# Re-timing of the gate-weight steps, the buffer initialisation of the attention section and the first output splits in the hybrid step kernel

A Trainium2 kernel in raw Bass, reviewed for correctness before it was run.

## The reference

~~~python
import jax, jax.numpy as jnp
from jax import lax
import numpy as np
D_MODEL = 1024
BATCH = 1
SEQ = 1024
DEPTH = 1
DEC_BATCH = 8
DEC_SEQ = 4
PAST_LEN = 8192
PAGE_SIZE = 128
N_BRANCH = 4
BRANCH_W = D_MODEL // 2
CONV_A_W = 3
A_GROUPS = 8
RET_HEADS = 4
RET_DK = BRANCH_W // RET_HEADS
RET_DV = BRANCH_W // RET_HEADS
ROPE_BASE = 10000.0
CONV_C_W = 31
C_GROUPS = 8
ML_HEADS = 4
ML_DK = BRANCH_W // ML_HEADS
CHUNK = 128
EPS = 1e-6
N_IN = 16 * BRANCH_W + 2 * ML_HEADS + N_BRANCH * D_MODEL
kernel_name = "hybrid_gated_parallel_conv_retnet_conformer_mlstm_step"
def _split_points():
    W = BRANCH_W
    sizes = [W] * 4 + [W] * 4 + [2 * W, W] + [W] * 5 + [ML_HEADS, ML_HEADS]
    return [int(v) for v in np.cumsum(sizes)]
def rmsnorm(x, g):
    xf = x.astype(jnp.float32)
    y = xf * lax.rsqrt(jnp.mean(xf * xf, axis=-1, keepdims=True) + EPS)
    return (y * g.astype(jnp.float32)).astype(x.dtype)
def layernorm(x, g, b):
    xf = x.astype(jnp.float32)
    mu = jnp.mean(xf, axis=-1, keepdims=True)
    var = jnp.mean(jnp.square(xf - mu), axis=-1, keepdims=True)
    y = (xf - mu) * lax.rsqrt(var + EPS) * g.astype(jnp.float32) + b.astype(jnp.float32)
    return y.astype(x.dtype)
def head_norm(y, g):
    yf = y.astype(jnp.float32)
    mu = jnp.mean(yf, axis=-1, keepdims=True)
    var = jnp.mean(jnp.square(yf - mu), axis=-1, keepdims=True)
    yn = ((yf - mu) * lax.rsqrt(var + EPS)).reshape(*y.shape[:-2], -1)
    return yn * g.astype(jnp.float32)
def causal_dwconv(u, buf, w):
    width = w.shape[0]
    ext = jnp.concatenate([buf.astype(u.dtype), u], axis=1)
    y = lax.conv_general_dilated(ext, w[:, None, :].astype(u.dtype), window_strides=(1,),
                                 padding="VALID", dimension_numbers=("NWC", "WIO", "NWC"),
                                 feature_group_count=u.shape[-1])
    return y, ext[:, ext.shape[1] - (width - 1):]
def rotary(x, pos):
    d = x.shape[-1]
    inv = ROPE_BASE ** (-jnp.arange(0, d, 2, dtype=jnp.float32) / d)
    ang = pos.astype(jnp.float32)[:, None] * inv[None, :]
    cos = jnp.cos(ang)[None, :, None, :]
    sin = jnp.sin(ang)[None, :, None, :]
    xf = x.astype(jnp.float32)
    x1, x2 = xf[..., : d // 2], xf[..., d // 2:]
    return jnp.concatenate([x1 * cos - x2 * sin, x1 * sin + x2 * cos], axis=-1).astype(x.dtype)
def _chunk_len(T):
    return CHUNK if T % CHUNK == 0 else T
def _to_chunks(a, L):
    b, T = a.shape[0], a.shape[1]
    return a.reshape(b, T // L, L, *a.shape[2:]).swapaxes(0, 1).astype(jnp.float32)
def retention_chunked(q, k, v, S0):
    bsz, T, H, _ = q.shape
    L = _chunk_len(T)
    log_g = jnp.log1p(-(2.0 ** (-5.0 - jnp.arange(H, dtype=jnp.float32))))
    idx = jnp.arange(L, dtype=jnp.float32)
    diff = idx[:, None] - idx[None, :]
    decay = jnp.where(diff >= 0, jnp.exp(jnp.maximum(diff, 0.0)[None] * log_g[:, None, None]), 0.0)
    q_dec = jnp.exp((idx[:, None] + 1.0) * log_g[None, :])
    k_dec = jnp.exp((L - 1.0 - idx)[:, None] * log_g[None, :])
    c_dec = jnp.exp(L * log_g)
    def step(S, inp):
        qc, kc, vc = inp
        sc = jnp.einsum('blhd,bshd->bhls', qc, kc) * decay[None]
        intra = jnp.einsum('bhls,bshe->blhe', sc, vc)
        inter = jnp.einsum('blhd,bhde->blhe', qc, S) * q_dec[None, :, :, None]
        S_new = S * c_dec[None, :, None, None] + jnp.einsum('bshd,bshe->bhde', kc * k_dec[None, :, :, None], vc)
        return S_new, intra + inter
    S, out = lax.scan(step, S0.astype(jnp.float32), (_to_chunks(q, L), _to_chunks(k, L), _to_chunks(v, L)))
    return out.swapaxes(0, 1).reshape(bsz, T, H, -1), S
def mlstm_chunked(q, k, v, i_pre, f_pre, C0, n0, m0):
    bsz, T, H, _ = q.shape
    L = _chunk_len(T)
    causal = jnp.tril(jnp.ones((L, L), dtype=bool))
    def step(carry, inp):
        C, n, m = carry
        qc, kc, vc, ic, fc = inp
        F = jnp.cumsum(jax.nn.log_sigmoid(fc), axis=1).transpose(0, 2, 1)
        ig = ic.transpose(0, 2, 1)
        logw = jnp.where(causal, F[..., :, None] - F[..., None, :] + ig[..., None, :], -jnp.inf)
        b = F + m[..., None]
        m_t = jnp.maximum(jnp.max(logw, axis=-1), b)
        wts = jnp.exp(logw - m_t[..., None])
        inter = jnp.exp(b - m_t)
        s = jnp.einsum('blhd,bshd->bhls', qc, kc) * wts
        num = jnp.einsum('bhls,bshe->bhle', s, vc) + jnp.einsum('blhd,bhde->bhle', qc, C) * inter[..., None]
        den = jnp.sum(s, axis=-1) + jnp.einsum('blhd,bhd->bhl', qc, n) * inter
        h = num / jnp.maximum(jnp.abs(den), jnp.exp(-m_t))[..., None]
        F_last = F[..., -1]
        g = F_last[..., None] - F + ig
        m_new = jnp.maximum(F_last + m, jnp.max(g, axis=-1))
        ws = jnp.exp(g - m_new[..., None])
        dec = jnp.exp(F_last + m - m_new)
        C_new = C * dec[..., None, None] + jnp.einsum('bhs,bshd,bshe->bhde', ws, kc, vc)
        n_new = n * dec[..., None] + jnp.einsum('bhs,bshd->bhd', ws, kc)
        return (C_new, n_new, m_new), h.transpose(0, 2, 1, 3)
    carry0 = (C0.astype(jnp.float32), n0.astype(jnp.float32), m0.astype(jnp.float32))
    xs = (_to_chunks(q, L), _to_chunks(k, L), _to_chunks(v, L), _to_chunks(i_pre, L), _to_chunks(f_pre, L))
    (C, n, m), h = lax.scan(step, carry0, xs)
    return h.swapaxes(0, 1).reshape(bsz, T, H, -1), C, n, m
def hybrid_layer(x, pos, buf_a, s_ret, buf_c, c_ml, n_ml, m_ml,
                 norm_g, w_in, conv_a_w, conv_c_w, conv_c_b, ln_c_g, ln_c_b,
                 ret_gn_g, ml_gn_g, ml_gate_b, w_br, w_out):
    bsz, T, _ = x.shape
    dt = x.dtype
    h = rmsnorm(x, norm_g)
    p = jnp.einsum('btd,dn->btn', h, w_in)
    (a_b, a_c, a_u, a_z, r_q, r_k, r_v, r_z, c_glu, c_z,
     m_q, m_k, m_v, m_o, m_z, m_i, m_f, g_all) = jnp.split(p, _split_points(), axis=-1)
    def heads(t, n):
        return t.reshape(bsz, T, n, -1)
    conv_a, new_buf_a = causal_dwconv(a_c * a_u, buf_a, conv_a_w)
    o_a = jax.nn.silu(a_z) * (a_b * conv_a)
    rq = rotary(heads(r_q, RET_HEADS), pos)
    rk = rotary(heads(r_k, RET_HEADS), pos) * (RET_DK ** -0.5)
    ret, new_s_ret = retention_chunked(rq, rk, heads(r_v, RET_HEADS), s_ret)
    o_r = jax.nn.silu(r_z) * head_norm(ret, ret_gn_g).astype(dt)
    glu_v, glu_g = jnp.split(c_glu, 2, axis=-1)
    conv_c, new_buf_c = causal_dwconv(glu_v * jax.nn.sigmoid(glu_g), buf_c, conv_c_w)
    conv_c = conv_c + conv_c_b.astype(dt)
    o_c = jax.nn.silu(c_z) * jax.nn.silu(layernorm(conv_c, ln_c_g, ln_c_b))
    i_pre = m_i + ml_gate_b[:ML_HEADS]
    f_pre = m_f + ml_gate_b[ML_HEADS:]
    hm, new_c, new_n, new_m = mlstm_chunked(heads(m_q, ML_HEADS), heads(m_k, ML_HEADS) * (ML_DK ** -0.5),
                                           heads(m_v, ML_HEADS), i_pre, f_pre, c_ml, n_ml, m_ml)
    hm = jax.nn.sigmoid(heads(m_o, ML_HEADS).astype(jnp.float32)) * hm
    o_m = jax.nn.silu(m_z) * head_norm(hm, ml_gn_g).astype(dt)
    branches = jnp.stack([o_a, o_r, o_c, o_m], axis=2)
    proj = jnp.einsum('btnw,nwd->btnd', branches, w_br)
    gates = jax.nn.sigmoid(g_all.reshape(bsz, T, N_BRANCH, D_MODEL))
    y = jnp.einsum('btd,de->bte', jnp.sum(gates * proj, axis=2), w_out)
    states = (new_buf_a.astype(dt), new_s_ret.astype(dt), new_buf_c.astype(dt),
              new_c.astype(dt), new_n.astype(dt), new_m.astype(dt))
    return x + y, states
def setup_inputs(seed: int = 0) -> dict:
    key = jax.random.key(seed)
    ks = jax.random.split(key, 24)
    W = BRANCH_W
    f32 = jnp.float32
    def nrm(k, shape, s):
        return jax.random.normal(k, shape, f32) * s
    return {
        "x_prompt": nrm(ks[0], (BATCH, SEQ, D_MODEL), 1.0),
        "x_sample": nrm(ks[1], (DEC_BATCH, DEC_SEQ, D_MODEL), 1.0),
        "state_conv_a": nrm(ks[2], (DEPTH, DEC_BATCH, CONV_A_W - 1, W), 1.0),
        "state_ret": nrm(ks[3], (DEPTH, DEC_BATCH, RET_HEADS, RET_DK, RET_DV), 0.1),
        "state_conv_c": nrm(ks[4], (DEPTH, DEC_BATCH, CONV_C_W - 1, W), 1.0),
        "state_mlstm_C": nrm(ks[5], (DEPTH, DEC_BATCH, ML_HEADS, ML_DK, ML_DK), 0.1),
        "state_mlstm_n": nrm(ks[6], (DEPTH, DEC_BATCH, ML_HEADS, ML_DK), 0.1),
        "state_mlstm_m": nrm(ks[7], (DEPTH, DEC_BATCH, ML_HEADS), 1.0),
        "norm_g": 1.0 + nrm(ks[8], (DEPTH, D_MODEL), 0.05),
        "w_in": nrm(ks[9], (DEPTH, D_MODEL, N_IN), D_MODEL ** -0.5),
        "conv_a_w": nrm(ks[10], (DEPTH, CONV_A_W, W), CONV_A_W ** -0.5),
        "conv_c_w": nrm(ks[11], (DEPTH, CONV_C_W, W), CONV_C_W ** -0.5),
        "conv_c_b": nrm(ks[12], (DEPTH, W), 0.02),
        "ln_c_g": 1.0 + nrm(ks[13], (DEPTH, W), 0.05),
        "ln_c_b": nrm(ks[14], (DEPTH, W), 0.02),
        "ret_gn_g": 1.0 + nrm(ks[15], (DEPTH, W), 0.05),
        "ml_gn_g": 1.0 + nrm(ks[16], (DEPTH, W), 0.05),
        "ml_gate_b": jnp.concatenate([nrm(ks[17], (DEPTH, ML_HEADS), 0.1),
                                      jnp.linspace(3.0, 6.0, ML_HEADS, dtype=f32)[None, :]
                                      + nrm(ks[18], (DEPTH, ML_HEADS), 0.1)], axis=-1),
        "w_br": nrm(ks[19], (DEPTH, N_BRANCH, W, D_MODEL), W ** -0.5),
        "w_out": nrm(ks[20], (DEPTH, D_MODEL, D_MODEL), D_MODEL ** -0.5),
        "final_g": 1.0 + nrm(ks[21], (D_MODEL,), 0.05),
    }
def reference(x_prompt, x_sample, state_conv_a, state_ret, state_conv_c, state_mlstm_C,
              state_mlstm_n, state_mlstm_m, norm_g, w_in, conv_a_w, conv_c_w, conv_c_b,
              ln_c_g, ln_c_b, ret_gn_g, ml_gn_g, ml_gate_b, w_br, w_out, final_g):
    W = BRANCH_W
    dt = x_prompt.dtype
    bp, tp = x_prompt.shape[0], x_prompt.shape[1]
    pos_p = jnp.arange(tp, dtype=jnp.int32)
    pos_s = PAST_LEN + jnp.arange(x_sample.shape[1], dtype=jnp.int32)
    z_buf_a = jnp.zeros((bp, CONV_A_W - 1, W), dt)
    z_ret = jnp.zeros((bp, RET_HEADS, RET_DK, RET_DV), jnp.float32)
    z_buf_c = jnp.zeros((bp, CONV_C_W - 1, W), dt)
    z_c = jnp.zeros((bp, ML_HEADS, ML_DK, ML_DK), jnp.float32)
    z_n = jnp.zeros((bp, ML_HEADS, ML_DK), jnp.float32)
    z_m = jnp.zeros((bp, ML_HEADS), jnp.float32)
    hp, hs = x_prompt, x_sample
    new_p = [[] for _ in range(6)]
    new_s = [[] for _ in range(6)]
    for l in range(DEPTH):
        wl = (norm_g[l], w_in[l], conv_a_w[l], conv_c_w[l], conv_c_b[l], ln_c_g[l], ln_c_b[l],
              ret_gn_g[l], ml_gn_g[l], ml_gate_b[l], w_br[l], w_out[l])
        hp, st_p = hybrid_layer(hp, pos_p, z_buf_a, z_ret, z_buf_c, z_c, z_n, z_m, *wl)
        hs, st_s = hybrid_layer(hs, pos_s, state_conv_a[l], state_ret[l], state_conv_c[l],
                                state_mlstm_C[l], state_mlstm_n[l], state_mlstm_m[l], *wl)
        for j in range(6):
            new_p[j].append(st_p[j])
            new_s[j].append(st_s[j])
    y_prompt = rmsnorm(hp, final_g)
    y_sample = rmsnorm(hs, final_g)
    sp = [jnp.stack(a, axis=0) for a in new_p]
    ss = [jnp.stack(a, axis=0) for a in new_s]
    return (y_prompt, y_sample, sp[0], ss[0], sp[1], ss[1], sp[2], ss[2],
            sp[3], ss[3], sp[4], ss[4], sp[5], ss[5])
_drawn_inputs = setup_inputs
def setup_inputs(seed=0):
    import zlib
    import numpy as np
    out = dict(_drawn_inputs(seed))
    spreads = {}
    factors = {'conv_c_b': 8.0, 'ln_c_g': 5.531, 'ln_c_b': 32.543, 'ret_gn_g': 4.073, 'ml_gn_g': 3.991}
    for name, (base, spread) in spreads.items():
        noise = np.random.default_rng([zlib.crc32(name.encode()), seed]).standard_normal(out[name].shape)
        drawn = base * np.exp(spread * noise) if base else spread * noise
        out[name] = __import__('jax').numpy.asarray(drawn.astype(out[name].dtype))
    for name, factor in factors.items():
        out[name] = (out[name] * factor).astype(out[name].dtype)
    return out
~~~

## The kernel before

This version passed the check below.

Parts that the change does not touch are left out, as marked.

~~~python
from contextlib import ExitStack
import concourse.bass as bass
from concourse import mybir
F32 = mybir.dt.float32
F32R = mybir.dt.float32r
ALU = mybir.AluOpType
ACT = mybir.ActivationFunctionType
P = 128
D = 1024
KD = D // P
TP, NB, TS = 1024, 8, 4
NS = NB * TS
T = TP + NS
BLK = T // 3
W = 512
HEADS = 4
CH = TP // P
EPS = 1e-6
KSCALE = float(P) ** -0.5
CW, AW = 31, 3
EXTW = TP + CW - 1 + NB * (TS + CW - 1)
CUEW = TP + AW - 1 + NB * (TS + AW - 1)
RING = 2
BANKS = 6
KP = 3
V_CW, V_AW, V_CB, V_LG, V_LB, V_RG, V_MG = 0, 31, 34, 35, 36, 37, 38
NV = 39
C_ID = 0
C_INT, C_WS, C_INTS, C_WSS, C_DEC, C_DECS, C_BM = 128, 132, 136, 140, 144, 148, 152
C1 = 160
C_TRI, C_MSK, C_TRIS, C_MSKS = 0, 128, 256, 288
C2 = 320
def make_plan():
    units, splits, plan = [], [], []
    def split_of(src, dst):
        splits.append((src, dst))
    def unit(kind, src, *info):
        units.append((kind, info, len(splits)))
        split_of(src, ("ring", len(units) - 1))
    def phase(group, tasks):
        first, at = len(units), 0
        for g in group:
            unit(*g)
        blocks = [(u, b) for u in range(first, len(units)) for b in range(3)]
        if not first:
            blocks[:6] = [(u, b) for b in range(3) for u in range(2)]
        for u, b in blocks:
            for half in range(2):
                plan.append(("blk", u, b, half))
                if b == 2 and half:
                    plan.append(("next",))
                plan.extend(tasks.pop(at, ()))
                at += 1
        for more in sorted(tasks):
            plan.extend(tasks[more])
    def spread(steps, start, stride):
        out = {}
        for i, s in enumerate(steps):
            out.setdefault(int(start + i * stride), []).extend(s)
        return out
    def attention(hd):
        t = [[("a", hd, 0)]]
        t += [[("b", hd, c - 1), ("a", hd, c)] for c in range(1, CH)]
        t += [[("b", hd, CH - 1), ("as", hd)], [("bs1", hd), ("pn", hd)], [("bs2", hd)],
              [("pr", hd)], [], [("pt", hd, 0)], [("pt", hd, 1)]]
        return t
    def cols(base, h):
        return ("wa", (base + h * P) // P)
    def mlstm(h):
        return [("mq", cols(5632, h), h), ("mk", cols(6144, h), h), ("mv", cols(6656, h), h), ("mo", cols(7168, h), h)]
    def ret(h):
        return [("rq", cols(2048, h), h + 4), ("rk", cols(2560, h), h + 4), ("rv", cols(3072, h), h + 4)]
    def z(hd):
        return [("z", cols(7680, hd) if hd < 4 else cols(3584, hd - 4), hd)]
    def glu(g):
        return [("cv", cols(4096, g), g), ("cg", cols(4608, g), g)]
    def branch_a(g):
        return [("ac", cols(512, g), g), ("au", cols(1024, g), g), ("ab", cols(0, g), g), ("az", cols(1536, g), g)]
    def project(n, order):
        group = []
        for j in range(KD):
            group += [("g", ("wg", n * KD + j), order, j), ("p", ("wb", n * KD + j), order, j)]
        return group
    gates = {10: [("m1",)], 11: [("m2",)], 14: [("m3",)], 15: [("m4",)], 19: [("m5",)], 22: [("m6",)], 24: [("m7",)]}
    for at, steps in spread([[("mw", i)] for i in range(CH)] + [[("mws",)]], 26, 1.15).items():
        gates[at] = steps
    phase([("if", ("wi", 0))] + mlstm(0) + z(0), gates)
    def late(group, late_unit):
        return group[:2] + late_unit + group[2:]
    for h in range(1, 4):
        if h == 1:
            phase(mlstm(1), spread(attention(0), 0, 1.65))
        else:
            phase(late(mlstm(h), z(h - 1)), spread(attention(h - 1), 0, 2.05))
    p = project(3, 0)
    phase(late(ret(0), z(3)) + p[:1], spread(attention(3), 0, 1.9))
    phase(p[1:], {})
    for h in range(1, 4):
        steps = attention(h + 3)
        tasks = spread(steps[:6], 0, 2)
        tasks.update(spread(steps[6:], 12, 1.3))
        phase(late(ret(h), z(h + 3)), tasks)
    p = project(1, 1)
    phase(late(glu(0), z(7)) + p[:1], spread(attention(7), 0, 1.5))
    phase(p[1:], {})
    def taps(g):
        return [[("tap0", g), ("tap", g, 1)]] + [[("tap", g, k)] for k in range(2, CW)]
    for g in range(1, 4):
        phase(glu(g) + branch_a(g - 1), spread(taps(g - 1), 0, 1.15))
    tasks = spread(taps(3), 0, 1.3)
    for b in range(3):
        tasks[42 + 14 * b] = [("ln0", b)]
        tasks[46 + 14 * b] = [("ln1", b)]
        tasks[50 + 14 * b] = [("ln2", b)]
    for g in range(4):
        tasks[86 + 5 * g] = [("ln3", g)]
    phase(branch_a(3) + project(0, 2), tasks)
    phase([("cz", cols(5120, g), g) for g in range(4)], {})
    body = len(plan)
    phase(project(2, 3), {})
    cut = len(splits)
    tail, n = plan[body:], 0
    del plan[body:]
    extra = []
    for s in tail:
        plan.append(s)
        if s == ("next",):
            n += 1
            if 2 <= n and len(extra) < 5:
                extra.append(n)
                plan.append(("extra", len(extra) - 1))
    last = len(units) - 1
    for b in range(2):
        plan.insert(plan.index(("blk", last, b, 1)) + 1, ("fin", b))
    order = []
    nxt = RING
    for s in plan:
        if s == ("next",):
            if nxt < cut:
                order.append(nxt)
            nxt += 1
        if s[0] == "extra":
            order.append(("x", s[1]))
    full = [splits[i] for i in range(RING)]
    where = {i: i for i in range(RING)}
    for o in order:
        if isinstance(o, int):
            where[o] = len(full)
            full.append(splits[o])
        else:
            full.append((("wo", o[1]), ("keep", o[1])))
    for r in range(RING):
        full.append((("wo", 6 + r), ("last", r)))
    full.append((("wo", 5), ("keep", 5)))
    units = [(k, i, where[s]) for k, i, s in units]
    return units, full, plan
UNITS, SPLITS, PLAN = make_plan()
NU, NSPL = len(UNITS), len(SPLITS)
LASTG = max(u for u in range(NU) if UNITS[u][0] == "g")
FREES = {k: "A" for k in ("mq", "mo", "if", "rv", "cv", "cg", "ac", "g")}
FREES |= {k: "V" for k in ("mk", "mv", "rq", "rk", "z", "au", "ab", "az", "cz", "p")}
def place(u, b):
    return 2 * b + u if u < 2 else 3 * u + b
def freed_counts():
    n, out = {"A": 0, "V": 0}, []
    for kind, _, _ in UNITS:
        for _ in range(3):
            e = FREES[kind]
            n[e] += 1
            out.append((e, n[e]))
    return out
FREED = freed_counts()
def running(kinds):
    n, out = 0, {}
    for u, (kind, _, _) in enumerate(UNITS):
        for b in range(3):
            if kind in kinds:
                out[(u, b)] = n
                n += 1
    return out
SGN = running(("z", "az", "cz", "cg"))
CBN = running(("cv", "ac"))
GN = running(("g",))
PN = running(("p",))
OSPLIT = {"M": 0, "R": 4, "A": 8, "C": 12}
def attn(hd, c):
    return hd * (CH + 1) + c
def hybrid_step(nc, xT, xtok, ngain, wa, wg, wi, wb, wo, vec, fg, gbias, c1, c2, decay, rot, ah, chist, m0, st,
                y, sa_p, sa_s, sc_p, sc_s, o_p, o_s, om_p, om_s):
    ctx = ExitStack()
    with ctx:
        base = -(-nc.sbuf_base // 32) * 32
        spot = [base]
        def at(name, shape, dt, offset):
            return nc.alloc_sbuf_tensor_at(name, shape, dt, offset=offset)
        def sb(name, shape, dt=F32):
            size = 4
            for s in shape[1:]:
                size *= s
            t = at(name, shape, dt, spot[0])
            spot[0] += -(-size // 32) * 32
            return t
        def sem(name):
            return ctx.enter_context(nc.semaphore(name))
# ... lines 205 to 219 left out
        x_at = spot[0]
        xt = at("xt", [P, 3, KD, BLK], F32, o_at)
        sq = [at(f"sq{i}", [P, KD, BLK], F32, acc_at + 4 * KD * BLK * i) for i in range(2)]
        rstd_b = at("rstd_b", [P, T], F32, acc_at + 8 * KD * BLK)
        ones = sb("ones", [P, P])
        x_at = spot[0]
# ... lines 226 to 232 left out
        rt_at = spot[0]
        rt = sb("rt", [P, CH + 1, P + 1])
        sg_at = spot[0]
        sg = [sb(f"sg{i}", [P, BLK]) for i in range(2)]
        small_at = spot[0]
        rb = at("rb", [P, BLK], F32, sg_at)
        v1s = at("v1s", [P, P + 1], F32, o_at + 12 * T)
        kx = at("kx", [P, NB, P], F32, o_at + 28 * T)
        v1 = sb("v1", [P, P + 1])
        kw = sb("kw", [P, P])
# ... lines 243 to 261 left out
        assert spot[0] <= o_at
        gif = at("gif", [8, T], F32, zs_at)
        spot[0] = tab_at
        gg = sb("gg", [P, CH + 1, 8])
# ... lines 266 to 270 left out
        mb = sb("mb", [P, 64])
        cm = [at(f"cm{i}", [32, P], F32, rt_at + 512 * i) for i in range(2)]
        ft = sb("ft", [32, P])
        nm = sb("nm", [P, P])
# ... lines 275 to 286 left out
        assert spot[0] <= tab_at + 4 * T
        ext = [at("ext0", [P, EXTW], F32, buf_at[0]), at("ext1", [P, EXTW], F32, buf_at[1])]
        cb = at("cb", [P, T], F32, buf_at[0] + 5312)
        cue = at("cue", [P, CUEW], F32, buf_at[1] + 5312)
        ahist = at("ahist", [P, HEADS, NB, 2], F32, buf_at[1] + 5312 + 4320)
        cao = at("cao", [P, HEADS, 2 + NB * 2], F32, buf_at[1] + 5312 + 4320 + 256)
        tu = at("tu", [P, BLK], F32, buf_at[0] + 5312 + 4224)
        cc = [at(f"cc{g}", [P, T], F32, zs_at + 4 * T * g) for g in range(4)]
        assert zs_at + 16 * T <= sg_at
        ta = at("ta", [P, T], F32, small_at)
        assert small_at + 4 * T <= att_end
        lnsq = at("lnsq", [P, 4, BLK], F32, buf_at[1])
        lnr = at("lnr", [P, BLK], F32, buf_at[0])
        sl = cb
        gs0 = at("gs0", [P, T], F32, buf_at[1])
        gs = [gs0, gs0, ta, at("gs3", [P, T], F32, x_at + 40960)]
        tp = [None, tu, tu, at("tp3", [P, BLK], F32, x_at + 45184)]
        wx_hi = [at(f"wx_hi{i}", [P, D], F32R, x_at + 8192 * i) for i in range(6)]
        wx_lo = [at(f"wx_lo{i}", [P, D], F32R, x_at + 8192 * i + 4096) for i in range(6)]
        spot[0] = o_at
        xr = [sb(f"xr{i}", [P, D]) for i in range(2)]
# ... lines 308 to 313 left out
        bank = [ctx.enter_context(nc.psum_tensor(f"bank{i}", [P, 512], F32)) for i in range(BANKS)]
        tb = ctx.enter_context(nc.psum_tensor("tb", [P, 512], F32))
        pb = ctx.enter_context(nc.psum_tensor("pb", [P, 512], F32))
# ... lines 317 to 418 left out
        def dst_of(d, n):
            kind, i = d
            if kind == "keep":
                return wx_hi[i][:, :], wx_lo[i][:, :]
            s = (NU + i) % RING if kind == "last" else i % RING
            return w_hi[s][:, 0:n], w_lo[s][:, 0:n]
        def walk(handlers):
# ... lines 426 to 478 left out
        def _(pe):
# ... lines 480 to 501 left out
            keep_busy(14)
            def blk(u, b, half):
                kind, info, s = UNITS[u]
                n = place(u, b)
# ... lines 506 to 564 left out
            def m7():
# ... lines 566 to 569 left out
                mm.then_inc(gate_pe, 1)
            def mw(c):
                t = tb if c % 2 else pb
                pe.wait_ge(gate_dve, max(8, 7 + c))
# ... lines 574 to 577 left out
                mm.then_inc(gate_pe, 1)
            def mws():
                pe.wait_ge(gate_dve, 15)
                for h in range(HEADS):
# ... lines 582 to 622 left out
            def bs1(hd):
# ... lines 624 to 627 left out
                pe.wait_ge(smp_in, 16 * (hd + 1))
                pe.matmul(pb[0:NS, 0:e], sw[:, 0:NS], v1s[:, 0:e], start=True, stop=True)
                for i in range(NB):
                    pe.matmul(pb[0:NS, P + 1:P + 1 + e], qm[:, NS * i:NS * i + NS], smp[:, i, 0:e], start=(i == 0), stop=(i == NB - 1))
                pe.wait_ge(kx_ready, hd + 1)
                state_half(hd, 0)
            def state_half(hd, half):
                e = width(hd)
                for i in range(4):
                    out = tb[:, 129 * i:129 * i + e] if i < 3 else pb[:, 258:258 + e]
                    mm = pe.matmul(out, kx[:, 4 * half + i, :], v1s[:, 0:e], start=True, stop=True)
                mm.then_inc(upd_ready, 1)
            def bs2(hd):
                pe.wait_ge(upd_done, 2 * hd + 1)
                state_half(hd, 1)
            def pt(hd, half):
                pe.wait_ge(norm_done, hd + 1)
                if half == 0:
                    pe.wait_ge(upd_done, 2 * hd + 2)
                    for g, t in ((0, tb), (1, pb)):
                        for c in range(4):
                            mm = pe.transpose(t[:, c * P:(c + 1) * P], rt[:, 4 * g + c, 0:P], ident)
                        mm.then_inc(pt_ready, 1)
                else:
                    pe.wait_ge(pt_used, 3 * hd + 1)
                    pe.transpose(tb[:, 0:NS], rt[0:NS, CH, 0:P], ident[0:NS, 0:NS]).then_inc(pt_ready, 1)
            def ln1(b):
                pe.wait_ge(pt_used, 24)
                pe.wait_ge(ln_dve, 4 * b + 1)
                pe.matmul(tb[:, 0:BLK], ones[:, :], lnsq[:, 0, :], start=True, stop=True).then_inc(ln_pe, 1)
            def ln2(b):
                pe.wait_ge(ln_dve, 4 * b + 3)
                pe.matmul(pb[:, 0:BLK], ones[:, :], lnsq[:, 0, :], start=True, stop=True).then_inc(ln_pe, 1)
            walk({"blk": blk, "m1": m1, "m3": m3, "m4": m4, "m5": m5, "m6": m6, "m7": m7, "mw": mw, "mws": mws,
                  "a": a, "b": b, "as": as_, "bs1": bs1, "bs2": bs2, "pt": pt, "ln1": ln1, "ln2": ln2})
            ring = bank + [tb, pb]
# ... lines 664 to 690 left out
        def _(act):
            own = Chain(act, act_step)
            nxt = [0]
            def split_hi(n):
# ... lines 695 to 697 left out
                if dst[0] == "ring" and dst[1] >= RING:
                    act.wait_ge(blk_done, place(dst[1] - RING, 2) + 1)
                if dst[0] == "last":
                    act.wait_ge(blk_done, place(NU + dst[1] - RING, 2) + 1)
                if dst == ("keep", 0):
# ... lines 703 to 752 left out
            def sigmoid_to_sg(u, b, src):
# ... lines 754 to 756 left out
                act.activation(sg[n % 2][:, :], src, ACT.Sigmoid).then_inc(sg_ready, 1)
            def blk(u, b):
                kind, info, _ = UNITS[u]
                n = place(u, b)
# ... lines 761 to 803 left out
            def m7():
                act.wait_ge(gate_dve, 8)
                act.activation(ex[:, :, :], ex[:, :, :], ACT.Exp).then_inc(gate_act, 1)
                act.activation(decs[:, :, :], decs[:, :, :], ACT.Exp).then_inc(gate_act, 1)
            def mw(c):
                act.wait_ge(gate_dve, 9 + c)
                act.activation(wt[:, c, :, :], wt[:, c, :, :], ACT.Exp).then_inc(gate_act, 1)
            def mws():
                act.wait_ge(gate_dve, 17)
                act.activation(wts[:, :, :], wts[:, :, :], ACT.Exp).then_inc(gate_act, 1)
            def a(hd, c):
# ... lines 815 to 830 left out
                if c == CH:
                    act.wait_ge(cn_final, 2 * hd + 2)
                    own(act.activation(v1s[0:r, 0:P], tb[0:r, P:2 * P], ACT.Copy))
                own.wait()
                act.sem_inc(kv_ready, 1)
# ... lines 836 to 882 left out
            def blk_and_out(u, b, half):
                if not half:
                    return
                blk(u, b)
                kind, info, _ = UNITS[u]
                if b == 2 and kind in ("az", "cz"):
                    g = info[0]
                    split_out((8 if kind == "az" else 12) + g, ta if kind == "az" else cc[g], g)
            def fin_first(part):
                act.wait_ge(blk_done, place(LASTG, 2) + 1)
                act.wait_ge(acc_done, 21 + part)
                for i in range(2):
                    ks = slice(7 * part, 7 + part)
                    act.activation(h_hi[:, ks, seg(i)], acc[:, ks, seg(i)], ACT.Copy).then_inc(fin_hi, 1)
            walk({"fin": fin_first, "blk": blk_and_out, "next": next_, "extra": lambda i: next_(), "m1": m1, "m2": m2, "m7": m7, "mw": mw,
                  "mws": mws, "a": a, "b": b, "as": as_, "bs1": bs1, "pr": pr, "pt": pt, "tap0": tap0,
                  "ln1": ln1, "ln2": ln2, "ln3": ln3})
            while nxt[0] < NSPL:
                next_()
            act.wait_ge(acc_final, 1)
            def fin(i):
                s = seg(i)
                act.activation(h_hi[:, :, s], acc[:, :, s], ACT.Copy).then_inc(fin_hi, 1)
            for i in range(9):
                if i + 2 < 9:
                    fin(i + 2)
                act.wait_ge(y_sum, 2 * i + 2)
                if i:
# ... lines 911 to 920 left out
        def _(pool):
# ... lines 922 to 967 left out
            def pt(hd, half):
                if half:
                    split_out(hd, zs, hd % 4)
            def blk(u, b, half):
                if not half:
                    return
# ... lines 974 to 994 left out
                    pool.dma_start(ext[g % 2][:, TP + CW - 1:].rearrange("p (n t) -> p n t", n=NB)[:, :, 0:CW - 1],
                                   chist[:, g]).then_inc(hist_in, 16)
                if b == 2 and kind in ("az", "cz"):
                    split_out((8 if kind == "az" else 12) + g, ta if kind == "az" else cc[g], g)
                    if kind == "az" and g == 3:
                        pool.wait_ge(cao_done, 4)
                        pool.dma_start(sa_p, cao[:, :, 0:2]).then_inc(misc_out, 16)
                        pool.dma_start(sa_s, cao[:, :, 2:18]).then_inc(misc_out, 16)
            def m7():
                pool.wait_ge(gate_dve, 7)
                pool.dma_start(om_p, mrow[0:1, 32:36]).then_inc(misc_out, 16)
                pool.dma_start(om_s, mns[:, :]).then_inc(misc_out, 16)
            walk({"blk": blk, "next": next_, "extra": lambda i: next_(), "m7": m7, "bs2": upd, "pr": pr, "pt": pt})
            while nxt[0] < NSPL:
                next_()
            pool.wait_ge(smp_out, 16 * 8)
            for i in range(2):
                pool.wait_ge(cn_out[i], 16 * 4)
                pool.wait_ge(ext_out[i], 64)
            pool.wait_ge(misc_out, 16 * 4)
        @block.vector
        def _(dve):
            own = Chain(dve, dve_step)
            TT = dve.tensor_tensor
            def lower(b):
                dve.wait_ge(hh_done, 2 * b + 2)
                TT(h_lo[:, KP:KD, tok(b)], xt[:, b, KP:KD, :], h_hi[:, KP:KD, tok(b)].bitcast(F32),
                   ALU.subtract).then_inc(hl_dve, 1)
            def root(b):
                dve.wait_ge(sqrt_done, b + 1)
                dve.reciprocal(rstd_b[:, tok(b)], rstd_b[:, tok(b)]).then_inc(recip_done, 1)
            for i in range(2):
                q = sq[0][:, 4 * i:4 * i + 4, :]
                dve.wait_ge(sq_done, i + 1)
                own(TT(q[:, 0:2, :], q[:, 0:2, :], q[:, 2:4, :], ALU.add))
                own.wait()
                TT(q[:, 0, :], q[:, 0, :], q[:, 1, :], ALU.add).then_inc(half_sum, 1)
            dve.wait_ge(ng_in, 16)
            root(0)
            for b in range(3):
                dve.wait_ge(recip_done, b + 1)
                dve.wait_ge(xt_in[2 * b], 16)
                dve.wait_ge(xt_in[2 * b + 1], 16)
                for k in range(KP, KD):
                    own(dve.scalar_tensor_tensor(xt[:, b, k, :], xt[:, b, k, :], ng[:, k:k + 1], rstd_b[:, tok(b)], ALU.mult,
                                                 ALU.mult))
                own.wait()
                dve.sem_inc(hn_dve, 1)
                lower(b)
                if b < 2:
                    root(b + 1)
            dve.wait_ge(const_in, 64)
            dve.wait_ge(hl_dve, 3)
            dve.wait_ge(hl_pool, 3)
            own(dve.memset(v1[:, P:P + 1], 1.0))
            own(dve.memset(qm[:, :], 0.0))
            own(dve.memset(gg[:, :, :], 0.0))
            own(dve.memset(nm[:, :], 0.0))
            own(dve.memset(ex[:, :, :], 0.0))
            own(dve.memset(ff[:, :], 0.0))
            own(dve.memset(aa[:, :], 0.0))
            own(dve.memset(nmt[:, :], 0.0))
            own(dve.memset(m0c[:, :], 0.0))
            own(dve.memset(mrow[:, :], 0.0))
            own.wait()
            def rotate(ps, dst, b, n):
                hw = P // 2
                c, s = tab[0:hw, tok(b)], tab[hw:P, tok(b)]
                own(TT(dst[0:hw, :], ps[0:hw, :], c, ALU.mult))
                own(TT(rb[0:hw, :], ps[hw:P, :], s, ALU.mult))
                own(TT(dst[hw:P, :], ps[0:hw, :], s, ALU.mult))
                TT(rb[hw:P, :], ps[hw:P, :], c, ALU.mult).then_inc(freed["V"], 1)
                own.wait()
                own(TT(dst[0:hw, :], dst[0:hw, :], rb[0:hw, :], ALU.subtract))
                dve.wait_ge(freed["V"], FREED[n][1])
                own(TT(dst[hw:P, :], dst[hw:P, :], rb[hw:P, :], ALU.add))
                own.wait()
            def blk(u, b, half):
                if not half:
                    return
                kind, info, _ = UNITS[u]
                n = place(u, b)
                ps = bank[n % BANKS][:, 0:BLK]
                free = lambda ins: ins.then_inc(freed["V"], 1)
                if kind in ("if", "mq", "mo", "rv", "cv", "ac", "g"):
                    return
                if kind in ("mk", "mv"):
                    hd = info[0]
                    dve.wait_ge(blk_done, n + 1)
                    if kind == "mk":
                        free(dve.tensor_scalar(qkv[hd % 2][:, 1, tok(b)], ps, KSCALE, None, ALU.mult))
                    else:
                        free(dve.tensor_copy(qkv[hd % 2][:, 2, tok(b)], ps))
                        if b == 2:
                            dve.wait_ge(freed["V"], FREED[n][1])
                            dve.sem_inc(qkv_dve, 1)
                elif kind in ("rq", "rk"):
                    hd = info[0]
                    dve.wait_ge(blk_done, n + 1)
                    dve.wait_ge(tab_in, 16)
                    rotate(ps, qkv[hd % 2][:, 0 if kind == "rq" else 1, tok(b)], b, n)
                    if kind == "rk" and b == 2:
                        dve.sem_inc(qkv_dve, 1)
                elif kind == "z":
                    hd, m = info[0], SGN[(u, b)]
                    dve.wait_ge(sg_ready, m + 1)
                    if b == 0 and hd:
                        dve.wait_ge(olo_done, hd)
                    TT(zs[:, tok(b)], ps, sg[m % 2][:, :], ALU.mult).then_inc(sg_used, 1)
# ... lines 1104 to 1229 left out
                    own.wait()
                f3 = fts[:, :].rearrange("h (n t) -> h n t", t=TS)
                mc = c3[0]
                own(TT(mls[:, :].unsqueeze(2), m0t[:, :].unsqueeze(2), mc[:, :, TS - 1:TS], ALU.max))
                own.wait()
                own(TT(mns[:, :].unsqueeze(2), mls[:, :].unsqueeze(2), f3[:, :, TS - 1:TS], ALU.add))
                own(TT(dms[:, :], m0t[:, :], mls[:, :], ALU.subtract))
                r3 = [rs[:, i, :].rearrange("h (n t) -> h n t", t=TS) for i in range(3)]
                mb0 = m0t[:, :].unsqueeze(2).to_broadcast([HEADS, NB, TS])
                own(dve.tensor_copy(r3[1], mb0))
                own(dve.tensor_copy(r3[2], mls[:, :].unsqueeze(2).to_broadcast([HEADS, NB, TS])))
                own(TT(r3[0], mc, mb0, ALU.max))
                own.wait()
                own(dve.tensor_scalar(rs[:, 0, :], rs[:, 0, :], -1.0, None, ALU.mult))
                own.wait()
                dve.sem_inc(gate_dve, 1)
            def m5():
                dve.wait_ge(gate_pe, 4)
                own(dve.tensor_copy(row[:, :], tb[0:1, 0:64]))
                own.wait()
                for c in range(CH):
                    s = slice(4 * c, 4 * c + 4)
                    own(TT(mrow[:, 36 + 4 * c:40 + 4 * c], mrow[:, s], row[:, s], ALU.max))
                    own.wait()
                    own(TT(mrow[:, 4 * c + 4:4 * c + 8], mrow[:, 36 + 4 * c:40 + 4 * c], row[:, 32 + 4 * c:36 + 4 * c], ALU.add))
                    own.wait()
                dve.sem_inc(gate_dve, 1)
            def m6():
                dve.wait_ge(gate_pe, 5)
                own(dve.tensor_copy(mcol[:, :], tb[0:32, 64:65]))
                own(dve.tensor_copy(mb[:, :], tb[:, 128:192]))
                own(dve.tensor_copy(decs[:, :, :], tb[:, 192:224].rearrange("p (h n) -> p h n", h=4)))
                own.wait()
                own(dve.tensor_scalar(nm[0:32, :], cm[1][:, :], mcol[:, :], -1.0, ALU.max, ALU.mult))
                own.wait()
                dve.sem_inc(gate_dve, 1)
            def m7():
                dve.wait_ge(gate_pe, 6)
                own(dve.tensor_copy(nmt[:, 0:32], pb[:, 0:32]))
                own(dve.tensor_copy(nmt[0:NS, 32:36], pb[0:NS, 32:36]))
                own(dve.tensor_copy(m0c[:, :], pb[0:NS, 36:44]))
                own.wait()
                a32 = slice(0, 32)
                s4 = slice(32, 36)
                own(TT(ex[:, 0, a32], nmt[:, a32], mb[:, 0:32], ALU.add))
                own(TT(ex[:, 1, :], nmt[:, :], ff[:, :], ALU.subtract))
                own(TT(ex[:, 2, a32], aa[:, a32], mb[:, 32:64], ALU.subtract))
                own(TT(ex[:, 3, a32], mb[:, 0:32], mb[:, 32:64], ALU.subtract))
                own(TT(ex[0:NS, 0, s4], nmt[0:NS, s4], m0c[:, 0:4], ALU.add))
                own(TT(ex[0:NS, 2, s4], aa[0:NS, s4], m0c[:, 4:8], ALU.subtract))
                own.wait()
                dve.sem_inc(gate_dve, 1)
            def mw(c):
                t = tb if c % 2 else pb
                dve.wait_ge(gate_pe, 7 + c)
                for h in range(HEADS):
                    r = 4 * c + h
                    own(dve.scalar_tensor_tensor(wt[:, c, h, :], t[:, h * P:(h + 1) * P], aa[:, r:r + 1],
                                                 cst2[:, C_MSK:C_MSK + P], ALU.add, ALU.min))
                own.wait()
                dve.sem_inc(gate_dve, 1)
            def mws():
                dve.wait_ge(gate_pe, 15)
                for h in range(HEADS):
                    own(dve.scalar_tensor_tensor(wts[:, h, :], pb[0:NS, h * NS:(h + 1) * NS], aa[0:NS, 32 + h:33 + h],
                                                 cst2[0:NS, C_MSKS:C_MSKS + NS], ALU.add, ALU.min))
                own.wait()
                dve.sem_inc(gate_dve, 1)
            def a(hd, c):
                n, h, r = attn(hd, c), hd % 4, (P if c < CH else NS)
                if c == 0:
                    if hd >= 2:
                        dve.wait_ge(cn_out[hd % 2], 16 * (hd // 2))
                    dve.memset(cn[hd % 2][:, :], 0.0).then_inc(cn_final, 1)
                    dve.wait_ge(cn_final, 2 * hd + 1)
                    if hd == 0:
                        dve.wait_ge(gate_act, 13)
                        own(dve.memset(rt[:, :, :], 1.0))
                        own.wait()
                    if hd % 4 == 0:
                        own(dve.memset(v1s[:, :], 0.0))
                        own(dve.memset(kx[:, :, :], 0.0))
                        own.wait()
                        own(dve.memset(v1s[0:NS, P:P + 1], 1.0))
                        own.wait()
                    if hd:
                        dve.wait_ge(upd_ready, 2 * hd)
                    if hd >= 4:
                        dve.wait_ge(decay_in, 16 * (hd - 3))
                if c == CH:
                    ws = head(hd)[1](CH)
                    own(dve.tensor_scalar(wm[:, :], cst[0:NS, C_BM:C_BM + NB], ws[0:NS], None, ALU.mult))
                    own.wait()
                    qs = qkv[hd % 2][:, 0, TP:T].rearrange("p (n t) -> p n t", n=NB)
                    own(dve.tensor_copy(qm[:, :].rearrange("p (n s) -> p n s", n=NB)[:, :, 0:TS], qs))
                    own.wait()
                w_ = (wt[:, c, h, :] if c < CH else wts[:, h, :]) if hd < 4 else \
                    (dk[:, 0:P] if c < CH else dk[0:NS, P:P + NS])
                if c:
                    dve.wait_ge(pb_ready, CH * hd + c)
                dve.wait_ge(kv_ready, n + 1)
                TT(sw[0:r, 0:r], tb[0:r, 3 * P:3 * P + r], w_, ALU.mult).then_inc(sw_ready, 1)
                if c == CH:
                    TT(kx[0:NS, :, :], tb[0:NS, 0:P].unsqueeze(1).to_broadcast([NS, NB, P]),
                       wm[:, :].unsqueeze(2).to_broadcast([NS, NB, P]), ALU.mult).then_inc(kx_ready, 1)
            def b(hd, c):
                n, e = attn(hd, c), width(hd)
                dec = head(hd)[2](c)
                dve.wait_ge(t1_ready, n + 1)
                s = cn[hd % 2]
                if c == CH - 1:
                    dve.scalar_tensor_tensor(s[:, 0:e], s[:, 0:e], dec, pb[:, 258:258 + e], ALU.mult, ALU.add).then_inc(cn_final, 1)
                else:
                    own(dve.scalar_tensor_tensor(s[:, 0:e], s[:, 0:e], dec, pb[:, 258:258 + e], ALU.mult, ALU.add))
                own(TT(rt[:, c, 0:e], t1[:, 0:e], pb[:, 0:e], ALU.add))
                own.wait()
                if c == CH - 1:
                    dve.wait_ge(cn_final, 2 * hd + 2)
                dve.sem_inc(num_done, 1)
            def state_half(hd, half):
                e = width(hd)
                dve.wait_ge(upd_ready, 2 * hd + 1 + half)
                for i in range(4):
                    src = tb[:, 129 * i:129 * i + e] if i < 3 else pb[:, 258:258 + e]
                    q = 4 * half + i
                    dec = decs[:, hd, q:q + 1] if hd < 4 else cst[:, C_DECS + hd - 4:C_DECS + hd - 3]
                    own(dve.scalar_tensor_tensor(smp[:, q, 0:e], smp[:, q, 0:e], dec, src, ALU.mult, ALU.add))
                own.wait()
                dve.sem_inc(upd_done, 1)
            def bs1(hd):
                n, e = attn(hd, CH), width(hd)
                dve.wait_ge(t1_ready, n + 1)
                own(TT(rt[0:NS, CH, 0:e], t1[0:NS, 0:e], pb[0:NS, 0:e], ALU.add))
                own.wait()
                dve.sem_inc(num_done, 1)
                state_half(hd, 0)
            def bs2(hd):
                state_half(hd, 1)
            def pn(hd):
                rows = [(c, P) for c in range(CH)] + [(CH, NS)]
                if hd < 4:
                    dcol = rt[:, :, P:P + 1]
                    exm = ex[:, 1, :].rearrange("p (c h) -> p c h", h=4)[:, :, hd:hd + 1]
                    d3 = den[:, :].unsqueeze(2)
# ... lines 1374 to 1379 left out
                    for c, r in rows:
                        own(dve.scalar_tensor_tensor(rt[0:r, c, 0:P], rt[0:r, c, 0:P], den[0:r, c:c + 1], so[0:r, c, :],
                                                     ALU.mult, ALU.mult))
                    own.wait()
                for c, r in rows:
                    own(dve.bn_stats(stat[:, c, :], rt[:, c, 0:P]))
                own.wait()
                for c, r in rows:
# ... lines 1388 to 1390 left out
            def pr(hd):
# ... lines 1392 to 1395 left out
                for c, r in rows:
                    own(dve.tensor_scalar(rt[0:r, c, 0:P], rt[0:r, c, 0:P], mv[0:r, c, 0:1], rstd[0:r, c:c + 1],
                                          ALU.subtract, ALU.mult))
                own.wait()
# ... lines 1400 to 1459 left out
            def fin_first(part):
                for i in range(2):
                    ks = slice(7 * part, 7 + part)
                    dve.wait_ge(fin_hi, 2 * part + i + 1)
                    TT(h_lo[:, ks, seg(i)], acc[:, ks, seg(i)], h_hi[:, ks, seg(i)].bitcast(F32), ALU.subtract).then_inc(fin_lo, 1)
            walk({"fin": fin_first, "blk": blk, "m1": m1, "m2": m2, "m3": m3, "m4": m4, "m5": m5, "m6": m6, "m7": m7, "mw": mw, "mws": mws,
                  "a": a, "b": b, "as": as_, "bs1": bs1, "bs2": bs2, "pn": pn, "pr": pr, "pt": pt, "tap": tap,
                  "ln0": ln0, "ln1": ln1, "ln2": ln2, "ln3": ln3})
            own.wait()
            dve.sem_inc(acc_final, 1)
            def fin(i):
                s = seg(i)
                dve.wait_ge(fin_hi, i + 3)
                TT(h_lo[:, :, s], acc[:, :, s], h_hi[:, :, s].bitcast(F32), ALU.subtract).then_inc(fin_lo, 1)
            dve.wait_ge(late_in, 32)
            for i in range(9):
                if i + 2 < 9:
                    fin(i + 2)
                dve.wait_ge(xr_in[i % 2], 16 * (i // 2 + 1))
                if i >= 2:
# ... lines 1480 to 1522 left out
def kernel(x_prompt, x_sample, state_conv_a, state_ret, state_conv_c, state_mlstm_C, state_mlstm_n, state_mlstm_m,
# ... lines 1524 to 1560 left out
    for name, a in ins.items():
        a = np.ascontiguousarray(a)
        arrays[f"in_{name}"] = a
        args[name] = nc.dram_tensor(f"in_{name}", a.shape, F32, kind="ExternalInput").ap()
    for name, shape in outs.items():
        args[name] = nc.dram_tensor(f"out_{name}", shape, F32, kind="ExternalOutput").ap()
# ... lines 1567 to 1582 left out
~~~

## The change

The change takes vector-engine work off busy stretches and puts it where that engine would otherwise wait. The zeroing of `v1s` and `kx` for the first head moves into the setup, and the ones-fill of `rt` moves into the first gate-weight step. The `mw`/`mws` steps start one slot earlier. The two early hi/lo splits of the accumulated result (`fin` 0 and 1) each come one block earlier, so the output projection can start sooner.

~~~diff
--- before.py
+++ after.py
@@ -81,9 +81,9 @@
         for j in range(KD):
             group += [("g", ("wg", n * KD + j), order, j), ("p", ("wb", n * KD + j), order, j)]
         return group
     gates = {10: [("m1",)], 11: [("m2",)], 14: [("m3",)], 15: [("m4",)], 19: [("m5",)], 22: [("m6",)], 24: [("m7",)]}
-    for at, steps in spread([[("mw", i)] for i in range(CH)] + [[("mws",)]], 26, 1.15).items():
+    for at, steps in spread([[("mw", i)] for i in range(CH)] + [[("mws",)]], 25, 1.15).items():
         gates[at] = steps
     phase([("if", ("wi", 0))] + mlstm(0) + z(0), gates)
     def late(group, late_unit):
         return group[:2] + late_unit + group[2:]
@@ -129,10 +129,10 @@
             if 2 <= n and len(extra) < 5:
                 extra.append(n)
                 plan.append(("extra", len(extra) - 1))
     last = len(units) - 1
-    for b in range(2):
-        plan.insert(plan.index(("blk", last, b, 1)) + 1, ("fin", b))
+    plan.insert(plan.index(("blk", last - 1, 2, 1)) + 1, ("fin", 0))
+    plan.insert(plan.index(("blk", last, 0, 1)) + 1, ("fin", 1))
     order = []
     nxt = RING
     for s in plan:
         if s == ("next",):
@@ -1045,8 +1045,15 @@
                     root(b + 1)
             dve.wait_ge(const_in, 64)
             dve.wait_ge(hl_dve, 3)
             dve.wait_ge(hl_pool, 3)
+            def sample_zeros():
+                own(dve.memset(v1s[:, :], 0.0))
+                own(dve.memset(kx[:, :, :], 0.0))
+                own.wait()
+                own(dve.memset(v1s[0:NS, P:P + 1], 1.0))
+                own.wait()
+            sample_zeros()
             own(dve.memset(v1[:, P:P + 1], 1.0))
             own(dve.memset(qm[:, :], 0.0))
             own(dve.memset(gg[:, :, :], 0.0))
             own(dve.memset(nm[:, :], 0.0))
@@ -1280,8 +1287,10 @@
                 own.wait()
                 dve.sem_inc(gate_dve, 1)
             def mw(c):
                 t = tb if c % 2 else pb
+                if c == 0:
+                    own(dve.memset(rt[:, :, :], 1.0))
                 dve.wait_ge(gate_pe, 7 + c)
                 for h in range(HEADS):
                     r = 4 * c + h
                     own(dve.scalar_tensor_tensor(wt[:, c, h, :], t[:, h * P:(h + 1) * P], aa[:, r:r + 1],
@@ -1303,16 +1312,10 @@
                     dve.memset(cn[hd % 2][:, :], 0.0).then_inc(cn_final, 1)
                     dve.wait_ge(cn_final, 2 * hd + 1)
                     if hd == 0:
                         dve.wait_ge(gate_act, 13)
-                        own(dve.memset(rt[:, :, :], 1.0))
-                        own.wait()
-                    if hd % 4 == 0:
-                        own(dve.memset(v1s[:, :], 0.0))
-                        own(dve.memset(kx[:, :, :], 0.0))
-                        own.wait()
-                        own(dve.memset(v1s[0:NS, P:P + 1], 1.0))
-                        own.wait()
+                    if hd == 4:
+                        sample_zeros()
                     if hd:
                         dve.wait_ge(upd_ready, 2 * hd)
                     if hd >= 4:
                         dve.wait_ge(decay_in, 16 * (hd - 3))
~~~

## The check

The check is the build for the chip, then a run in the instruction-level simulator with its race detector on. The run must end, and the outputs must be finite and agree with the reference within bounds. The ways it can end:

A. it passes
B. a data race: two accesses to the same memory (SBUF, PSUM or DRAM) that nothing orders, a PSUM bank conflict among them
C. a semaphore race: a wait that different increments can meet, or an increment or clear that is not ordered with a wait and can change what the wait sees
D. deadlock or hang: instructions wait on each other for ever, whether the build finds the cycle, the simulator stops, or the run times out
E. NaN or inf turns up in an output or on the way
F. wrong values: finite, but they differ from the reference by more than the check allows
G. a read of memory that was never written or still holds another tile's data, or an access out of bounds
H. the build refuses the kernel: no space, an operand or instruction that the hardware rules do not allow, or a check of the builder such as low-precision accumulation
I. the chip stops the program with an error

## The review, before the run

**`v1s` and `kx` zeroed in the setup.** Both alias `xt`. `xt` spans 4·3·8·352 = 33792 bytes = 32T from `o_at`; `v1s` sits at `o_at + 12 * T` and `kx` at `o_at + 28 * T`. In `xt` terms `v1s` starts at block 1, k=1, which is below `KP` and outside DVE's share. `kx` starts at block 2, k=5, in DVE's share.
- The memsets follow `dve.wait_ge(hl_dve, 3)` and `dve.wait_ge(hl_pool, 3)`. `lower(2)` has already waited `hh_done` >= 6. The rounding copies and both subtractions that read `xt` are therefore finished.
- Nothing live across `a(0, 0)` can sit in those bytes, because the old code zeroed them there. Output slot 3 has the same offsets, but it is first filled by the split of head 3, after attention 3.
- ACT's write of `v1s` still waits `cn_final` 2·hd+2, which DVE raises much later. DVE's write of `kx` follows the `own.wait()` in `sample_zeros`.
- Heads 0 and 4 were the only cases of `hd % 4 == 0`. Head 4 keeps its call at the same place.

**`rt` filled in `mw(0)`.** `cm[0]` and `cm[1]` lie at `rt_at` and `rt_at + 512`.
- The last visible reader is `m6`, which forms `nm` from `cm[1]` and then does `own.wait()`.
- Any PE read of `cm` up to `m7` is covered: DVE waited `gate_pe` 6 in `m7`, before the memset.
- PE's `mw(0)` can overlap the memset. The algebra needs only −max(cm, m), which is `nm`, in its own storage.
- The `own.wait()` ending `mw(0)` completes the fill before any `rt` use in attention. `a(0, 0)` keeps its `gate_act` 13 wait for the weights.

**Gate steps from 25.** The slots are 25, 26, 27, 28, 29, 30, 31, 33, 34. None collides with `m7` at 24, and all fit the 36 halves of the phase, so `gates[at] = steps` overwrites nothing.
- `gate_pe` runs 1 to 6 through `m7`, then 7+c, then 15. `gate_dve` is 8 after `m7` and 9+c after `mw(c)`.
- PE waits `max(8, 7 + c)`, so reuse of `tb` or `pb` waits for the consumer two steps back. `mws` waits 15, which is `mw(6)`, the previous user of `pb`.

**`fin` moved.** `last` is p7 and `last - 1` is g7, equal to `LASTG`. Both `plan.index` targets exist.
- `fin(0)` overwrites `h_hi`, and ACT still waits `blk_done` for `place(LASTG, 2) + 1`, so the last gate matmuls have read it. DVE's `h_lo` write follows through `fin_hi`.
- `fin_hi` is 1 to 4 over the two parts; the later `fin(i)` waits `i + 3`, unchanged. `seg(0)` and `seg(1)` need only the first token block: k 0..6 at `acc_done` 21, k 7 at 22.
- Inserting before `next` is harmless. The p7 weight split was issued at the `next` after p6, so p7 does not wait on the one now delayed.

**Least trusted place.** DVE now stops at `fin(0)` right after g7 and needs `acc_done` 21; at `fin(1)` it needs 22 right after p7 block 0.
- If the elided `p` code signals each accumulation inside its own block, 7·3 = 21 and then 22 are already posted.
- If it signalled only at the start of the following p block, DVE would hold 20 and hang. The old placement would have tolerated that.
- A one-block-late count would need a special case for the first block. DVE's visible handlers usually finish with `own.wait()` and `sem_inc`. The immediate signal is much more likely.

Numerics are unchanged: the same operations on the same values. `rt`, `v1s` and `kx` are still fully written before their first read. No allocation changes.

Chances: A 0.83, B 0.05, C 0.01, D 0.07, E 0.01, F 0.01, G 0.01, H 0.01, I 0.00.

Forecast: A

## The result

The version passed the check.

## Which parts matter

Each of these was run through the same check:

- the change without its part at lines 1284 to 1284 (from `dve.wait_ge(gate_pe, 7 + c)`) of the kernel before: read memory that it had not written, or went out of bounds ("RuntimeError: Attempt to read data for sbuf tensor rt_75 (id: 32) accessed memory that's partially uninitialized")
- the change without its part at lines 1307 to 1314 (from `own(dve.memset(rt[:, :, :], 1.0))`) of the kernel before: passed the check

## Why

The full version passed, and two runs with a part left out decide two points. Without the new `own(dve.memset(rt[:, :, :], 1.0))` in `mw(0)`, the run stopped with "Attempt to read data for sbuf tensor rt_75 (id: 32) accessed memory that's partially uninitialized". Without the change to `a(hd, c)`, so with the old fills kept there as well, it passed. The deletion therefore only saves work, and it relies on each fill having a new home. The first run shows this for `rt`; for `v1s` and `kx` it follows from the code (not run).

**The `rt` fill.** For the sample chunk only 32 rows are written, by `TT(rt[0:NS, CH, 0:e], ...)`. `dve.bn_stats(stat[:, c, :], rt[:, c, 0:P])` reads all 128 partitions for every `c`, `CH` included. For heads below 4, `dcol = rt[:, :, P:P + 1]` also spans every row. The fill supplies the rest. The message does not name the reading instruction; these are the visible candidates.

The fill also overwrites `cm[0]` and `cm[1]`, which share `rt_at`. The last visible reader, `m6`, ends in `own.wait()`. PE reads issued up to its `m7` are behind `dve.wait_ge(gate_pe, 6)`. The `own.wait()` at the end of `mw(0)` completes the fill before `b(0, 0)` writes `rt`. The same fill between the writing of `cm[1]` and `m6` would have destroyed the `cm[1]` that `nm` is made from (not run).

**`v1s` and `kx` zeros.** Both lie inside `xt`. A block of `xt` is 11264 bytes and a k row 1408. `v1s`, at 12·1056 = 12672, begins block 1, k = 1. `kx`, at 29568, begins block 2, k = 5, and its 4096 bytes reach into k = 7. The call stands after `dve.wait_ge(hl_dve, 3)` and `dve.wait_ge(hl_pool, 3)`. `lower(2)` had already waited for `hh_done` at 6. A call above those waits could have hit normalised input still in use (not run).

The fills matter. At `c == CH` only `sw[0:NS, 0:NS]` is rewritten, yet `pe.matmul(pb[0:NS, 0:e], sw[:, 0:NS], v1s[:, 0:e], ...)` contracts over all 128 partitions. Rows 32 to 127 of `sw` keep what the chunk before left, and those rows of `v1s` are read with them, so they must have been written. Head 4 keeps its call. Heads 0 and 4 were the only ones with `hd % 4 == 0`.

**Start at 25.** The slots are 25 to 31, 33 and 34, within 36 halves. `m7` sits at 24, and `gates[at] = steps` replaces an entry. A start of 24 would have dropped `m7`. PE would then wait in `mw(0)` for `gate_dve` at 8, which only `m7` on DVE, earlier in the plan, could have raised (not run). With `m7` kept, `pe.wait_ge(gate_dve, max(8, 7 + c))` still ties reuse of `tb` and `pb` to the consumer two steps back.

**`fin`.** `last - 1` is the last gate unit, so `act.wait_ge(blk_done, place(LASTG, 2) + 1)` is just satisfied at `fin(0)`, and `h_hi` is free to overwrite. `acc_done` must be 21, that is seven `p` units of three blocks, before p7; and 22 after p7 block 0. The pass shows that both counts arrive. A `fin(1)` before p7 block 0 would make DVE wait, through `fin_hi`, for a count of 22 that needs its own later work on that block, since `FREES` gives `p` to DVE (not run).

The evidence does not settle where the left-out `p` code raises `acc_done`, or which left-out lines use the bytes of `v1s` and `kx` between setup and attention. The pass only shows that no harm came of either. No timing is shown, so the gain is open too.

## On a chip

The pass gives no run on a chip and no measured time. The Trainium skill page "VectorE: DVE Perf Modes" says that between two consecutive Vector instructions order on the queue alone does not make the later read see the earlier write; the moved fills have `own.wait()` calls after them in the code. The missing `rt` fill, at which the simulator stopped, might on a chip show only as old bytes; nothing shown tells.

## The review in hindsight

The forecast was right. The deciding step was to find a new writer ahead of the first use for each deleted fill: `rt` in `mw(0)`, `v1s` and `kx` in the setup, and head 4's call kept. The run without the `rt` fill confirms this for `rt`; no run left out the `v1s` and `kx` zeros in the setup.

The doubt about `acc_done` was well placed. It was answered by likelihood, because the `p` code is left out, and the pass bears the answer out.

One step was weaker than it read: "Nothing live across `a(0, 0)` can sit in those bytes, because the old code zeroed them there." That rules out data that must survive `a(0, 0)`. It does not rule out a temporary written after the setup and dead before `a(0, 0)`, which the old fill would have cleaned up and the new one would not. The visible allocations placed from `o_at` over those bytes are `xt`, `v1s` and `kx`; the output slots, which the review also puts there, are allocated in left-out lines. Listing every buffer over those bytes with its times of use would have been the fuller argument.

The review also did not say why the fills are needed, namely that full-height reads such as `bn_stats` over `rt` follow writes of 32 rows.

## What to carry to other kernels

When a fill is moved earlier, check both ends: every reader and writer of whatever shared those bytes must be finished at the new place, and no other buffer's write may land on them between the new place and the last use that needs the fill. Look for reads that span all partitions after a write of a few rows, since these can make the fill necessary; dropping the `rt` fill here ended in a read of unwritten memory. Before deleting an old fill, find for each part of it that is still read another writer that is ordered ahead of the first read, and match them one by one.
